# A change to a kernel

A Trainium2 kernel in raw Bass. Each change is traced through the code before it is run; then its result is given, and at the end why.

## The inputs

From the reference program:

~~~python
D_MODEL = 1024
BATCH = 1
SEQ = 256
DEPTH = 1
ATTN_GROUPS = ((128, 1), (512, 4), (2048, 16))
N_ATTN_GROUPS = len(ATTN_GROUPS)
ATTN_HEADS = 8
ATTN_HEAD_DIM = D_MODEL // 16
ATTN_GROUP_WIDTH = ATTN_HEADS * ATTN_HEAD_DIM
ATTN_QKV_WIDTH = N_ATTN_GROUPS * ATTN_GROUP_WIDTH
RET_HEADS = 4
RET_KEY_DIM = D_MODEL // 8
RET_VALUE_DIM = 2 * RET_KEY_DIM
RET_QK_WIDTH = RET_HEADS * RET_KEY_DIM
RET_V_WIDTH = RET_HEADS * RET_VALUE_DIM
RET_CHUNK = 128
N_BRANCHES = 2
IN_SPLITS = (ATTN_QKV_WIDTH, ATTN_QKV_WIDTH, ATTN_QKV_WIDTH,
             RET_QK_WIDTH, RET_QK_WIDTH, RET_V_WIDTH, RET_V_WIDTH,
             D_MODEL, D_MODEL)
IN_WIDTH = sum(IN_SPLITS)
N_EXPERT_GROUPS = 4
EXPERTS_PER_GROUP = 8
N_EXPERTS = N_EXPERT_GROUPS * EXPERTS_PER_GROUP
TOP_K_IN_GROUP = 2
EXPERT_FF = D_MODEL // 2
EPS = 1e-6
kernel_name = "hybrid_dilated_attn_retention_hmoe_block"
_drawn_inputs = setup_inputs
def setup_inputs(seed: int = 0) -> dict:
    key = jax.random.key(seed)
    ks = jax.random.split(key, 16)
    f32 = jnp.float32
    nrm = lambda k, shape, fan_in: jax.random.normal(k, shape, f32) * (fan_in ** -0.5)
    gain = lambda k, shape: 1.0 + 0.01 * jax.random.normal(k, shape, f32)
    return {
        "x": jax.random.normal(ks[0], (BATCH, SEQ, D_MODEL), f32),
        "g_mix": gain(ks[1], (DEPTH, D_MODEL)),
        "w_in": nrm(ks[2], (DEPTH, D_MODEL, IN_WIDTH), D_MODEL),
        "w_attn_branch": nrm(ks[3], (DEPTH, ATTN_GROUP_WIDTH, D_MODEL), ATTN_GROUP_WIDTH),
        "w_ret_branch": nrm(ks[4], (DEPTH, RET_V_WIDTH, D_MODEL), RET_V_WIDTH),
        "w_out": nrm(ks[5], (DEPTH, D_MODEL, D_MODEL), D_MODEL),
        "g_ffn": gain(ks[6], (DEPTH, D_MODEL)),
        "w_group_router": nrm(ks[7], (DEPTH, D_MODEL, N_EXPERT_GROUPS), D_MODEL),
        "b_group_router": 0.01 * jax.random.normal(ks[8], (DEPTH, N_EXPERT_GROUPS), f32),
        "w_expert_router": nrm(ks[9], (DEPTH, D_MODEL, N_EXPERTS), D_MODEL),
        "b_expert_router": 0.01 * jax.random.normal(ks[10], (DEPTH, N_EXPERTS), f32),
        "w_gate": nrm(ks[11], (DEPTH, N_EXPERTS, D_MODEL, EXPERT_FF), D_MODEL),
        "w_up": nrm(ks[12], (DEPTH, N_EXPERTS, D_MODEL, EXPERT_FF), D_MODEL),
        "w_down": nrm(ks[13], (DEPTH, N_EXPERTS, EXPERT_FF, D_MODEL), EXPERT_FF),
        "g_final": gain(ks[14], (D_MODEL,)),
    }
def setup_inputs(seed=0):
    import zlib
    import numpy as np
    out = dict(_drawn_inputs(seed))
    spreads = {}
    factors = {'b_group_router': 3.907, 'b_expert_router': 8.0, 'g_final': 33.124, 'g_ffn': 3.133}
    for name, (base, spread) in spreads.items():
        noise = np.random.default_rng([zlib.crc32(name.encode()), seed]).standard_normal(out[name].shape)
        drawn = base * np.exp(spread * noise) if base else spread * noise
        out[name] = __import__('jax').numpy.asarray(drawn.astype(out[name].dtype))
    for name, factor in factors.items():
        out[name] = (out[name] * factor).astype(out[name].dtype)
    return out
~~~

## The kernel

This version passes the check below. Parts that the changes do not touch are left out, as marked.

~~~python
from contextlib import ExitStack
import numpy as np
import concourse.bass as bass
from concourse import mybir
ALU = mybir.AluOpType
ACT = mybir.ActivationFunctionType
AX_X = mybir.AxisListType.X
F32 = mybir.dt.float32
F32R = mybir.dt.float32r
I32 = mybir.dt.int32
U32 = mybir.dt.uint32
BF16 = mybir.dt.bfloat16
P = 128
GROUPS = ((128, 1), (512, 4), (2048, 16))
HEADS = 8
HEAD_DIM = 64
RET_HEADS = 4
N_GROUPS = 4
PER_GROUP = 8
EPS = 1e-6
SLOTS = 32
TEAM = 4
MASKED = -1e30
def chain(eng, sem, base):
    count = [0]
    def link(ins):
        count[0] += 1
        ins.then_inc(sem, 1)
        eng.wait_ge(sem, base + count[0])
    return link, count
def hybrid_block(nc, x, g_mix, w_in, w_attn, w_ret, w_out, g_ffn, w_router, b_router,
                 w_gate, w_up, w_down, g_final, out):
    T, D = x.shape
    TT = T // P
    KT = D // P
    NG = len(GROUPS)
    AW = HEADS * HEAD_DIM
    RK = D // 8
    RV = 2 * RK
    E, _, FF = w_gate.shape
    FT = FF // P
    NP = E // TEAM
    PAIRS = HEADS // 2
    NR = N_GROUPS + E
    ROUNDS = T // SLOTS
    PASSES = ROUNDS * NP
    CH = 4
    HALF = D // 2
    assert TEAM * SLOTS == P
    assert TT == 2 and KT == 8 and RK == P and HALF == 512 and FT * P == 512 and E == N_GROUPS * PER_GROUP
    COL_Q, COL_K, COL_V = 0, NG * AW, 2 * NG * AW
    COL_RQ = 3 * NG * AW
    COL_RK = COL_RQ + RET_HEADS * RK
    COL_RV = COL_RK + RET_HEADS * RK
    COL_RG = COL_RV + RET_HEADS * RV
    COL_GA = COL_RG + RET_HEADS * RV
    COL_GR = COL_GA + D
# ... lines 58 to 67 left out
    x_v = x.rearrange("(a p) d -> p a d", p=P)
    out_v = out.rearrange("(a p) d -> p a d", p=P)
    with ExitStack() as ctx:
        def sb(name, shape, dt=F32):
            return ctx.enter_context(nc.sbuf_tensor(name, shape, dt))
        def sem(name):
            return ctx.enter_context(nc.semaphore(name))
        ps = ctx.enter_context(nc.psum_tensor("ps", [P, 8, 512], F32))
        RAW = 1024
        ring_at = -(-nc.sbuf_base // 32) * 32
        ring = sb("ring", [P, 6, 4096])
        split = nc.alloc_sbuf_tensor_at("split", [P, CH, 2, RAW], F32R, offset=ring_at + 4096 * 4)
# ... lines 80 to 83 left out
        xs = store[:, 0:TT * D].rearrange("p (a d) -> p a d", a=TT)
# ... lines 85 to 92 left out
        ident = sb("ident", [P, P])
        before = sb("before", [P, P], BF16)
# ... lines 95 to 98 left out
        mix_k = sb("mix_k", [P, KT])
# ... lines 100 to 109 left out
        ss = sb("ss", [P, 4, TT])
        ms = sb("ms", [P, 4, TT])
# ... lines 112 to 118 left out
        UC = [NG * T, NG * P]
        work_at = -(-nc.sbuf_base // 32) * 32
        work = sb("work", [P, 4 * (UC[0] + UC[1])])
        def carve(at):
            def take(n):
                at[0] += n
                return work[:, at[0] - n:at[0]]
            return take
        take = carve([0])
        probs = [take(UC[u // 2]) for u in range(4)]
        probsT = [take(UC[u // 2]) for u in range(4)]
        take = carve([0])
        junk = take(D)
        dist_i = take(T).bitcast(I32)
        resid_i = take(T).bitcast(I32)
        resid_f = take(T)
        dist = take(T)
        all_ones = take(P)
        spread = take(T).rearrange("p (a q) -> p a q", a=TT)
        roots = take(T)
        normed = hn[:, :, :, :].rearrange("p a k q -> p (a k q)").rearrange("p (k t) -> p k t", k=KT)
        take = carve([0])
        qkR = take(4 * T).rearrange("p (a t) -> p a t", a=4)
        attR = [take(3 * P) for _j in range(2)]
        vR, swish = (mid[:, a:a + TT * 2 * RV].rearrange("p (a n) -> p a n", a=TT) for a in (0, TT * 2 * RV))
        take = carve([3072])
        oR = take(TT * 2 * RV).rearrange("p (a n) -> p a n", a=TT)
        take = carve([0])
        merged = take(KT * T).rearrange("p (k t) -> p k t", k=KT)
        merged_lo = nc.alloc_sbuf_tensor_at("merged_lo", [P, KT, T], F32R, offset=work_at + 4 * KT * T)
        take = carve([0])
        x2 = take(TT * D).rearrange("p (a d) -> p a d", a=TT)
        h2T = take(KT * T).rearrange("p (k t) -> p k t", k=KT)
        take = carve([0])
# ... lines 153 to 158 left out
        take = carve([0])
        hidT = take(FT * P).rearrange("p (f s) -> p f s", f=FT)
        take = carve([KT * P])
# ... lines 162 to 193 left out
        order = sb("order", [1, 2, PASSES], I32)
        last_pass = sb("last_pass", [1, 1], I32)
        first_team = sb("first_team", [1, 1], I32)
        gatedT = sb("gatedT", [P, T])
        logitsT = gatedT[:, 0:P]
        started = nc.alloc_sbuf_tensor_at("started", [1, PASSES, NP], F32, offset=wr_at)[:, :, :]
        order_f = gatedT[0:1, 0:PASSES]
        begin_f = gatedT[0:1, PASSES:2 * PASSES]
        res = hn[:, :, :, :].rearrange("p a k q -> p a (k q)")
        s_x = [sem(f"s_x{t}") for t in range(TT)]
        s_gain = sem("s_gain")
        s_wr = sem("s_wr")
        s_gk = sem("s_gk")
        s_mix = sem("s_mix")
        dist_done, dil_done, bias_done = sem("dist_done"), sem("dil_done"), sem("bias_done")
        ones_done, spread_done, roots_psum, roots_ev, normed_done = (sem("ones_done"), sem("spread_done"), sem("roots_psum"),
                                                                     sem("roots_ev"), sem("normed_done"))
        wr_ready = sem("wr_ready")
        proj_done, x2_ev = sem("proj_done"), sem("x2_ev")
        raw_loaded = [sem(f"raw_loaded{s}") for s in range(CH)]
        hi_ready, lo_ready, chunk_used = sem("hi_ready"), sem("lo_ready"), sem("chunk_used")
        gate_loaded, up_loaded = sem("gate_loaded"), sem("up_loaded")
        down_loaded = sem("down_loaded")
        early = sem("early")
        order_chain, order_ready = sem("order_chain"), sem("order_ready")
        first_ready = sem("first_ready")
# ... lines 220 to 226 left out
        sq_done = sem("sq_done")
        ms_done = sem("ms_done")
# ... lines 229 to 270 left out
        GI = D // 256
        Q_RET = 3 * PAIRS
        TWOS = RET_HEADS // 2
        Q_GATE = Q_RET + 3 * TWOS
        Q_ATTN = Q_GATE + GI
        Q_WRET = Q_ATTN + PAIRS // CH
        Q_OUT = Q_WRET + 2 * RET_HEADS // CH
        QUADS = Q_OUT + KT // CH
        W_A, W_R, W_G, W_B = 2 * NG * P, 4 * RV, 2 * 512, D
        def raw(s, n):
            return ring[:, 0, s * RAW:s * RAW + n]
        def parts(s, n, steps, in_place=False):
            both = (high_part[:, s, 0:n], low_part[:, s, 0:n]) if in_place else (split[:, s, 0, 0:n], split[:, s, 1, 0:n])
            return [one.rearrange("p (k n) -> p k n", k=steps) for one in both]
        def is_in_place(Q):
            return isinstance(Q, int) and Q >= Q_GATE
        slots = [ring[:, s, :] for s in range(6)] + [oRT_slot[:, :], mid[:, :], store[:, :], hT_slot[:, :],
                                                         spare[:, :]]
        MERGED = ((0, 1), (1, 2), (2, 4), (4, 6), (6, 8))
        G_AT, U_AT, D_AT = (3, 4, 5, 10), (7, 0, 1, 2), (8, 9, 6)
        def final_pass(eng):
            return eng.value_load(last_pass[0:1, 0:1], min_val=NP - 1, max_val=PASSES - 1)
        def bank(b, n=512):
            return ps[:, b, 0:n]
        def banks(b, n=1024):
            return ps[:, b:b + 2, :].rearrange("p b n -> p (b n)")[:, 0:n]
        def s_cols(u):
            return (banks(4, UC[0]), banks(2, UC[0]), bank(6, UC[1]), bank(7, UC[1]))[u]
        block = ctx.enter_context(nc.Block())
        @block.sync
        def _(sp):
            for t in range(TT):
                sp.dma_start(xs[:, t, :], x_v[:, t, :]).then_inc(s_x[t], 16)
            def load_quad(Q, piece, after_use=False, fill=(None,) * CH):
                for s in range(CH):
                    if after_use:
                        sp.wait_ge(chunk_used, CH * Q + s + 1 - CH)
                    elif not isinstance(Q, int) or Q > 0:
                        sp.wait_ge(lo_ready, CH * Q + s + 1 - CH)
                    for m in range(2):
                        if isinstance(Q, int) and Q >= Q_ATTN and m == 1:
                            sp.sem_inc(raw_loaded[s], 16)
                        else:
                            sp.dma_start(*piece(s, m)).then_inc(raw_loaded[s], 16)
                    if fill[s] is not None:
                        slot, view, i = fill[s]
                        quarter(slot, view[:, bass.ds(i * 1024, 1024)], i)
            def columns_of(view, n_parts, width, i):
                def piece(s, m):
                    dst = raw(s, 2 * n_parts * width).rearrange("p (k g n) -> p k g n", k=2, g=n_parts)
                    return dst[:, m], view[:, 2 * s + m, :, bass.ds(i * width, width)]
                return piece
            def plain_columns(col, width, i):
                def piece(s, m):
                    dst = raw(s, 2 * width).rearrange("p (k n) -> p k n", k=2)
                    return dst[:, m], w_in_v[:, 2 * s + m, bass.ds(col + i * width, width)]
                return piece
            def full_rows(view, c):
                def piece(s, m):
                    return raw(s, D), view[:, c + s, :]
                return piece
            def quarter(slot, src, i):
                sp.dma_start(slots[slot][:, bass.ds(i * 1024, 1024)], src).then_inc(early, 16)
            def load_pair(i):
                load_quad(3 * i, columns_of(attn_v[0], NG, P, i))
                quarter(3, wg_v[0][:, bass.ds(i * 1024, 1024)], i)
                load_quad(3 * i + 1, columns_of(attn_v[1], NG, P, i))
                quarter(4, wg_v[1][:, bass.ds(i * 1024, 1024)], i)
                load_quad(3 * i + 2, columns_of(attn_v[2], NG, P, i))
                quarter(5, wg_v[2][:, bass.ds(i * 1024, 1024)], i)
                quarter(10, wg_v[3][:, bass.ds(i * 1024, 1024)], i)
# ... lines 342 to 344 left out
            sp.dma_start(gain[:, :], g_final.partition_broadcast(P)).then_inc(s_gain, 16)
            def first_home(at, end):
                sp.dma_start(d3_home[:, at:end], wd_v[3][:, at:end]).then_inc(early, 16)
            for i in range(TWOS):
                load_quad(Q_RET + 3 * i, columns_of(qk_v, 2, 2 * RK, i))
# ... lines 350 to 355 left out
            def expert(view, p, j):
                e = TEAM * p + j
                return view[e] if isinstance(e, int) else view[bass.ds(e, 1)].rearrange("e p n -> (e p) n")
            def load_whole(p, view, at, js, loaded):
                for j in js:
                    sp.dma_start(slots[at[j]], expert(view, p, j)).then_inc(loaded, 16)
# ... lines 362 to 378 left out
            def load_tail(p):
                sp.dma_start(d3_tail, expert(wd_v, p, 3)[:, 2 * D:4 * D]).then_inc(down_loaded, 16)
            def load_ups_downs(p, done):
                sp.wait_ge(up_done, done)
                load_whole(p, wu_v, U_AT, range(TEAM), up_loaded)
                sp.wait_ge(down_done[1], done)
                load_whole(p, wd_v, D_AT, (0, 1, 2), down_loaded)
                sp.dma_start(d3_home[:, :], expert(wd_v, p, 3)[:, 0:2 * D]).then_inc(down_loaded, 16)
                load_tail(p)
# ... lines 388 to 408 left out
            def team_of(n):
                return sp.value_load(order[0:1, 0, bass.ds(n, 1)], min_val=0, max_val=NP - 1)
# ... lines 411 to 422 left out
            def last_piece(j, at, n_words, loaded):
                if j < 3:
                    to = slots[D_AT[j]][:, at:at + n_words]
                else:
                    to = d3_home[:, at:at + n_words] if at < 2 * D else d3_tail[:, at - 2 * D:at - 2 * D + n_words]
                sp.dma_start(to, expert(wd_v, q, j)[:, at:at + n_words]).then_inc(loaded, 16)
# ... lines 429 to 435 left out
            for t in range(TT):
                for h in range(2):
                    sp.wait_ge(fin[t], h + 1)
                    cols = slice(h * HALF, (h + 1) * HALF)
                    sp.dma_start(out_v[:, t, cols], res[:, t, cols]).then_inc(s_out, 16)
            sp.wait_ge(s_out, 16 * TT * 2)
        @block.gpsimd
        def _(pool):
            link, _n = chain(pool, pool_chain, 0)
            link(pool.memset(ident[:, :], 0.0))
            pool.affine_select(out=ident[:, :], in_=ident[:, :], compare_op=ALU.not_equal, fill=1.0, base=0,
                               pattern=[[-1, P]], channel_multiplier=1).then_inc(const_ready, 1)
            pool.memset(half_neg[:, :], -0.5).then_inc(const_ready, 1)
            def inv_root(n):
                for t in range(TT):
                    pool.wait_ge(ms_done, TT * n + t + 1)
                    pool.tensor_tensor(out=rstd[:, n, t:t + 1], in0=ms[:, n, t:t + 1], in1=half_neg[:, 0:1],
                                       op=ALU.pow).then_inc(rstd_done, 1)
            pool.iota(dist_i[:, :], pattern=[[1, T]], base=-P, channel_multiplier=-1).then_inc(const_ready, 1)
            pool.iota(dist, pattern=[[1, T]], base=-P, channel_multiplier=-1,
                      allow_small_or_imprecise_dtypes=True).then_inc(dist_done, 1)
            link(pool.iota(age[:, :], pattern=[[1, T]], base=0, channel_multiplier=-1,
                           allow_small_or_imprecise_dtypes=True))
            pool.affine_select(out=age[:, 0:P], in_=age[:, 0:P], compare_op=ALU.is_ge, fill=-MASKED, base=0,
                               pattern=[[1, P]], channel_multiplier=-1).then_inc(age_done, 1)
            link(pool.memset(before[:, :], 1.0))
            pool.affine_select(out=before[:, :], in_=before[:, :], compare_op=ALU.is_gt, fill=0.0, base=0,
                               pattern=[[1, P]], channel_multiplier=-1).then_inc(const_ready, 1)
            pool.memset(ones[:, :], 1.0).then_inc(const_ready, 1)
            pool.iota(slot_ids[:, :], pattern=[[1, ROUNDS * SLOTS]], base=1, channel_multiplier=0,
                      allow_small_or_imprecise_dtypes=True).then_inc(const_ready, 1)
            pool.iota(rev_ids[:, :], pattern=[[-1, NR]], base=NR, channel_multiplier=0,
                      allow_small_or_imprecise_dtypes=True).then_inc(const_ready, 1)
            pool.iota(expert_ids[:, :], pattern=[[1, E]], base=0, channel_multiplier=0,
                      allow_small_or_imprecise_dtypes=True).then_inc(const_ready, 1)
            link(pool.memset(ident_b[:, :], 0.0))
            pool.affine_select(out=ident_b[:, :], in_=ident_b[:, :], compare_op=ALU.not_equal, fill=1.0, base=0,
                               pattern=[[-1, NP]], channel_multiplier=1).then_inc(const_ready, 1)
            pool.wait_ge(const_ready, 2)
            inv_root(0)
            for g, (window, _dil) in enumerate(GROUPS):
                if g == 0:
                    pool.wait_ge(dist_done, 1)
                else:
                    pool.wait_ge(dil_done, g)
                ins = pool.affine_select(out=bias_t[:, g, :], in_=dist if g == 0 else bias_t[:, g, :], compare_op=ALU.is_ge,
                                         fill=MASKED, base=P, pattern=[[-1, T]], channel_multiplier=1)
                if window < T:
                    link(ins)
                    ins = pool.affine_select(out=bias_t[:, g, :], in_=bias_t[:, g, :], compare_op=ALU.is_ge, fill=MASKED,
                                             base=window - P, pattern=[[1, T]], channel_multiplier=-1)
                ins.then_inc(bias_done, 1)
            for i in range(TWOS):
                pool.wait_ge(rvar, i + 1)
                pool.tensor_tensor(out=rstdR[:, :], in0=meanvar[:, :, 1], in1=half_neg[:, :],
                                   op=ALU.pow).then_inc(rrstd, 1)
            inv_root(1)
            inv_root(2)
        @block.scalar
        def _(act):
            act.dma_start(mix_k[:, :], g_mix.rearrange("(p k) -> p k", k=KT)).then_inc(s_mix, 16)
            def high(Q, s, n):
                act.wait_ge(raw_loaded[s], 32 * Q + 32)
                if not isinstance(Q, int) or Q > 0:
                    act.wait_ge(chunk_used, CH * Q + s + 1 - CH)
                high_of = high_part[:, s, 0:n] if is_in_place(Q) else split[:, s, 0, 0:n]
                act.activation(high_of, raw(s, n), ACT.Copy).then_inc(hi_ready, 1)
            for t in range(TT):
                act.wait_ge(s_x[t], 16)
                if t > 0:
                    act.wait_ge(sq_done, t)
                act.activation(junk, xs[:, t, :], ACT.Square, accum_out=ss[:, 0, t:t + 1]).then_inc(sq_done, 1)
            def normed_high(m):
                act.wait_ge(normed_done, 2 * m + 2)
                act.activation(hT[:, 0, 2 * m:2 * m + 2, :], normed[:, 2 * m:2 * m + 2, :], ACT.Copy).then_inc(hT_act, 1)
            high(0, 0, W_A)
            act.wait_ge(roots_psum, 1)
            act.activation(roots, bank(4, T), ACT.Copy).then_inc(roots_ev, 1)
            for m in range(CH):
                normed_high(m)
                if m < CH - 1:
                    high(0, m + 1, W_A)
            def attention(i, n_next):
                for s in range(CH):
                    high(3 * i + 1, s, W_A)
                act.wait_ge(chunk_used, CH * (3 * i + 1))
                act.activation(qT.rearrange("p g t -> p (g t)"), banks(0, NG * T), ACT.Copy,
                               scale=float(HEAD_DIM) ** -0.5).then_inc(aq_ev, 1)
                for s in range(CH):
                    high(3 * i + 2, s, W_A)
                for u in range(4):
                    act.wait_ge(as_ready, 4 * i + u + 1)
                    act.activation(probs[u], probs[u], ACT.Exp, bias=negmax[:, u:u + 1],
                                   accum_out=den[:, u:u + 1]).then_inc(ap_ready, 1)
                high(3 * i + 3, 0, n_next)
                for n, u in enumerate((0, 1)):
                    act.wait_ge(apt_done, 4 * i + n + 1)
                    act.activation(probsT[u], s_cols(u), ACT.Copy).then_inc(apt_act, 1)
                for s in range(1, CH):
                    high(3 * i + 3, s, n_next)
                act.wait_ge(aoT_done, i + 1)
                at = slice(i, i + 1) if isinstance(i, int) else bass.ds(i, 1)
                act.activation(oAT[:, 0, at, :].rearrange("p a t -> p (a t)"), bank(4, T), ACT.Copy).then_inc(aoT_hi, 1)
            with act.Fori(0, PAIRS - 1) as i:
                attention(i, W_A)
            attention(PAIRS - 1, W_R)
            def turned_high(i):
                act.wait_ge(roT_done, i + 1)
                act.activation(oRT[:, 0, 4 * i:4 * i + 4, :].rearrange("p a t -> p (a t)"), banks(4),
                               ACT.Copy).then_inc(roT_hi, 1)
            act.wait_ge(age_done, 1)
            for h in range(RET_HEADS):
                act.activation(decay[:, h, :], age[:, :], ACT.Exp,
                               scale=float(np.log1p(-2.0 ** (-5.0 - h)))).then_inc(decay_done, 1)
            for i in range(TWOS):
                for s in range(CH):
                    high(Q_RET + 1 + 3 * i, s, W_R)
                act.wait_ge(chunk_used, CH * (Q_RET + 1 + 3 * i))
                act.activation(qkR.rearrange("p a t -> p (a t)"), banks(0), ACT.Copy).then_inc(rqk_ev, 1)
                if i > 0:
                    turned_high(i - 1)
# ... lines 557 to 564 left out
                act.wait_ge(chunk_used, CH * (Q_RET + 2 + 3 * i))
                act.activation(vR.rearrange("p a t -> p (a t)"), banks(2), ACT.Copy).then_inc(rv_ev, 1)
                for s in range(CH):
                    if s == CH - 1:
# ... lines 569 to 589 left out
            def square_rows(t):
                act.wait_ge(sq_done, TT + t)
                act.wait_ge(x2_ev, 2 * t + 2)
                act.activation(hn[:, t, :, :].rearrange("p k q -> p (k q)"), x2[:, t, :], ACT.Square,
                               accum_out=ss[:, 1, t:t + 1]).then_inc(sq_done, 1)
# ... lines 595 to 610 left out
            def one_pass(n):
                act.wait_ge(gate_done, n + 1)
                act.activation(sg, bank(2), ACT.Silu).then_inc(silu_done, 1)
                act.wait_ge(hidT_done, n + 1)
                act.activation(hidT.rearrange("p f s -> p (f s)"), bank(0), ACT.Copy).then_inc(hidT_ev, 1)
                for h in range(2):
                    act.wait_ge(down_done[h], n + 1)
                    act.activation(yS[:, h * HALF:(h + 1) * HALF], bank(2 + h), ACT.Copy).then_inc(yS_ev[h], 1)
            one_pass(0)
            act.wait_ge(sched_ready, 2)
            with act.Fori(1, final_pass(act) + 1) as n:
                one_pass(n)
            def square_half(h, t):
                ins = act.activation(junk[:, h * HALF:(h + 1) * HALF], bank(4 + 2 * t + h), ACT.Square,
                                     accum_out=ss[:, 3 - h, t:t + 1])
                return ins
            act.wait_ge(sq_done, 2 * TT)
            for t in range(TT):
                act.wait_ge(stream_half, t + 1)
# ... lines 630 to 632 left out
            for t in range(TT):
                act.wait_ge(stream_done, t + 1)
                if t > 0:
                    act.wait_ge(sq_done, 2 * TT + t)
                square_half(1, t).then_inc(sq_done, 1)
            act.wait_ge(rstd_done, 2 * TT + 1)
            for h in range(2):
                cols = slice(h * HALF, (h + 1) * HALF)
                act.wait_ge(weighed[0], h + 1)
                act.activation(res[:, 0, cols], res[:, 0, cols], ACT.Copy, scale=rstd[:, 2, 0:1]).then_inc(fin[0], 1)
        @block.vector
        def _(dve):
            link, _n = chain(dve, dve_chain, 0)
            def low(Q, s, n):
                dve.wait_ge(hi_ready, CH * Q + s + 1)
                if is_in_place(Q):
                    dve.tensor_tensor(low_part[:, s, 0:n], raw(s, n), high_part[:, s, 0:n].bitcast(F32),
                                      ALU.subtract).then_inc(lo_ready, 1)
                else:
                    dve.tensor_tensor(split[:, s, 1, 0:n], raw(s, n), split[:, s, 0, 0:n].bitcast(F32),
                                      ALU.subtract).then_inc(lo_ready, 1)
            def permuted(ap):
                return ap.rearrange("q (p k) -> q k p", k=KT)
            for j in range(2):
                link(dve.memset(slope[:, j:j + 1], 2.0 ** (-8.0 * (j + 1) / HEADS)))
            dve.sem_inc(aoT_lo, 1)
            dve.memset(all_ones, 1.0).then_inc(ones_done, 1)
            dve.wait_ge(const_ready, 3)
            dve.wait_ge(dist_done, 1)
            for g in range(1, NG):
                link(dve.tensor_single_scalar(resid_i, dist_i, GROUPS[g][1] - 1, ALU.bitwise_and))
                link(dve.tensor_copy(resid_f, resid_i))
                dve.scalar_tensor_tensor(bias_t[:, g, :], resid_f, MASKED, dist, ALU.mult, ALU.add).then_inc(dil_done, 1)
                dve.wait_ge(dil_done, g)
            for t in range(TT):
                dve.wait_ge(sq_done, t + 1)
                dve.tensor_scalar(ms[:, 0, t:t + 1], ss[:, 0, t:t + 1], 1.0 / D, EPS, ALU.mult, ALU.add).then_inc(ms_done, 1)
                dve.wait_ge(rstd_done, t + 1)
                dve.tensor_scalar(spread[:, t, :], ident[:, :], rstd[:, 0, t:t + 1], None, ALU.mult).then_inc(spread_done, 1)
            dve.wait_ge(s_mix, 16)
            low(0, 0, W_A)
            dve.wait_ge(roots_ev, 1)
            def norm_columns(m):
                dve.wait_ge(hT_psum, 3 if m < 2 else 4)
                for k in (2 * m, 2 * m + 1):
                    dve.scalar_tensor_tensor(normed[:, k, :], ps[:, k // 2, (k % 2) * T:(k % 2 + 1) * T], mix_k[:, k:k + 1],
                                             roots, ALU.mult, ALU.mult).then_inc(normed_done, 1)
            def normed_low(m):
                dve.wait_ge(hT_act, m + 1)
                dve.tensor_tensor(hT[:, 1, 2 * m:2 * m + 2, :], normed[:, 2 * m:2 * m + 2, :],
                                  hT[:, 0, 2 * m:2 * m + 2, :].bitcast(F32), ALU.subtract).then_inc(hT_dve, 1)
            norm_columns(0)
            norm_columns(1)
            normed_low(0)
            low(0, 1, W_A)
            normed_low(1)
            norm_columns(2)
            low(0, 2, W_A)
            normed_low(2)
            norm_columns(3)
            low(0, 3, W_A)
            normed_low(3)
            dve.wait_ge(bias_done, NG)
            def attention(i, n_next):
                for s in range(CH):
                    low(3 * i + 1, s, W_A)
                for s in range(CH):
                    if s == 2:
                        dve.wait_ge(chunk_used, CH * (3 * i + 2))
                        dve.tensor_copy(kT.rearrange("p g t -> p (g t)"), banks(2, NG * T)).then_inc(ak_ev, 1)
                    low(3 * i + 2, s, W_A)
                def normalise(u):
                    dve.wait_ge(ap_ready, 4 * i + u + 1)
                    dve.reciprocal(rden[:, u:u + 1], den[:, u:u + 1]).then_inc(ap_rden, 1)
                    dve.wait_ge(ap_rden, 4 * i + u + 1)
                    dve.tensor_scalar(probs[u], probs[u], rden[:, u:u + 1], None, ALU.mult).then_inc(ap_norm, 1)
                for u in range(4):
                    span = T if u < 2 else P
                    dve.wait_ge(as_done, 4 * i + u + 1)
                    dve.scalar_tensor_tensor(probs[u].rearrange("p (g s) -> p g s", g=NG),
                                             bias_t[:, :, T - span:T], slope[:, u % 2:u % 2 + 1],
                                             s_cols(u).rearrange("p (g s) -> p g s", g=NG),
                                             ALU.mult, ALU.add).then_inc(as_chain, 1)
                    dve.wait_ge(as_chain, 4 * i + u + 1)
                    dve.tensor_reduce(negmax[:, u:u + 1], probs[u], AX_X, ALU.max, negate=True).then_inc(as_ready, 1)
                    if u == 2:
                        normalise(0)
                for u in range(1, 4):
                    normalise(u)
                dve.tensor_scalar(slope[:, :], slope[:, :], 2.0 ** (-16.0 / HEADS), None, ALU.mult).then_inc(slope_chain, 1)
                dve.wait_ge(chunk_used, CH * (3 * i + 3))
                dve.tensor_copy(vA.rearrange("p a g n -> p a (g n)"), ps[:, 0:2, 0:NG * P]).then_inc(av_ev, 1)
                for n, u in enumerate((2, 3)):
                    dve.wait_ge(apt_done, 4 * i + 2 + n + 1)
                    dve.tensor_copy(probsT[u], s_cols(u)).then_inc(apt_dve, 1)
                for s in range(CH):
                    low(3 * i + 3, s, n_next)
                dve.wait_ge(aoT_hi, i + 1)
                at = slice(i, i + 1) if isinstance(i, int) else bass.ds(i, 1)
                dve.tensor_tensor(oAT[:, 1, at, :].rearrange("p a t -> p (a t)"), bank(4, T),
                                  oAT[:, 0, at, :].bitcast(F32).rearrange("p a t -> p (a t)"),
                                  ALU.subtract).then_inc(aoT_lo, 1)
                dve.wait_ge(slope_chain, i + 1)
            with dve.Fori(0, PAIRS - 1) as i:
                attention(i, W_A)
            attention(PAIRS - 1, W_R)
            def turned_low(i):
                dve.wait_ge(roT_hi, i + 1)
                tiles = slice(4 * i, 4 * i + 4)
                dve.tensor_tensor(oRT[:, 1, tiles, :].rearrange("p a t -> p (a t)"), banks(4),
                                  oRT[:, 0, tiles, :].bitcast(F32).rearrange("p a t -> p (a t)"),
                                  ALU.subtract).then_inc(roT_lo, 1)
            for i in range(TWOS):
                n_next = W_R if i < TWOS - 1 else W_G
# ... lines 747 to 806 left out
            def weigh_branch(u):
                tiles = slice(*MERGED[u])
                b = MERGED[u][0] // 2
                if b < KT // 2 - 1:
                    dve.wait_ge(bR_done, b + 1)
                else:
                    dve.wait_ge(chunk_used, CH * (Q_WRET + 2))
                dve.tensor_tensor(gateR[:, tiles, :], ps[:, 0:KT // 2, :].rearrange("p b (c t) -> p (b c) t", c=2)[:, tiles, :],
                                  gateR[:, tiles, :], ALU.mult).then_inc(b_tmp, 1)
            def add_branch(u):
                tiles = slice(*MERGED[u])
                dve.wait_ge(b_tmp, u + 1)
                dve.tensor_tensor(merged[:, tiles, :], merged[:, tiles, :], gateR[:, tiles, :], ALU.add).then_inc(b_sum, 1)
            def merged_low(u):
                tiles = slice(*MERGED[u])
                dve.wait_ge(b_hi, u + 1)
                dve.tensor_tensor(merged_lo[:, tiles, :], merged[:, tiles, :], merged_hi[:, tiles, :].bitcast(F32),
                                  ALU.subtract).then_inc(b_ready, 1)
# ... lines 825 to 869 left out
            def per_row(k, n):
                return r1[:, k, :].unsqueeze(2).to_broadcast([P, TT, n])
# ... lines 872 to 902 left out
            def each(table, t, p):
                return table[:, t, bass.ds(TEAM * p, TEAM)].unsqueeze(2).to_broadcast([P, TEAM, SLOTS])
            def place_tokens(p, at):
                for t in range(TT):
                    dve.tensor_tensor(onehot[:, t, :].rearrange("p (j s) -> p j s", j=TEAM),
                                      slot_ids[:, bass.ds(at, SLOTS)].unsqueeze(1).to_broadcast([P, TEAM, SLOTS]),
                                      each(pos, t, p), ALU.is_equal).then_inc(P_built, 1)
            def weigh_tokens(p, n):
                dve.wait_ge(P_built, TT * n + TT)
                for t in range(TT):
                    dve.tensor_tensor(gated[:, t, :].rearrange("p (j s) -> p j s", j=TEAM),
                                      onehot[:, t, :].rearrange("p (j s) -> p j s", j=TEAM), each(gate, t, p),
                                      ALU.mult).then_inc(Pg_built, 1)
            def evict_part(u):
                dve.wait_ge(gather_part, u + 1)
                steps = slice(2 * u, 2 * u + 2)
                dve.tensor_tensor(xg[:, steps, :], bank(u % 2, 2 * P).rearrange("p (k s) -> p k s", k=2),
                                  gain_s[:, steps].unsqueeze(2).to_broadcast([P, 2, P]), ALU.mult).then_inc(xg_ev, 1)
            def evict_gather(n):
                for h in range(2):
                    dve.wait_ge(gather_done, 2 * n - 1 + h)
                    steps = slice(4 * h, 4 * h + 4)
                    dve.tensor_tensor(xg[:, steps, :], bank(h).rearrange("p (k s) -> p k s", k=4),
                                      gain_s[:, steps].unsqueeze(2).to_broadcast([P, 4, P]), ALU.mult).then_inc(xg_ev, 1)
            def finish_pass(n):
                dve.wait_ge(silu_done, n + 1)
                dve.wait_ge(up_done, n + 1)
                dve.tensor_tensor(hid, sg, bank(3), ALU.mult).then_inc(hid_ready, 1)
                dve.wait_ge(pgt_done, n + 1)
                dve.tensor_copy(gatedT[:, :], bank(1, T)).then_inc(pgt_ev, 1)
# ... lines 933 to 968 left out
            order_link(dve.tensor_reduce(order_f, started, AX_X, ALU.add))
            dve.tensor_scalar(order[:, 0, :], order_f, -1.0, None, ALU.add).then_inc(order_ready, 1)
            order_link(dve.tensor_tensor(started, started, begins, ALU.mult))
            order_link(dve.tensor_reduce(begin_f, started, AX_X, ALU.max))
# ... lines 973 to 984 left out
            def weigh(h, t):
                cols = slice(h * HALF, (h + 1) * HALF)
                dve.tensor_tensor(res[:, t, cols], bank(4 + 2 * t + h), gain[:, cols], ALU.mult).then_inc(weighed[t], 1)
            dve.wait_ge(s_gain, 16)
            for t in range(TT):
                dve.wait_ge(sq_half, t + 1)
                weigh(0, t)
                dve.tensor_scalar(ms[:, 3, t:t + 1], ss[:, 3, t:t + 1], 1.0 / D, EPS, ALU.mult, ALU.add).then_inc(ms_half, 1)
            for t in range(TT):
                dve.wait_ge(ms_half, t + 1)
                dve.wait_ge(sq_done, 2 * TT + t + 1)
                dve.scalar_tensor_tensor(ms[:, 2, t:t + 1], ss[:, 2, t:t + 1], 1.0 / D, ms[:, 3, t:t + 1],
                                         ALU.mult, ALU.add).then_inc(ms_done, 1)
                weigh(1, t)
            dve.wait_ge(rstd_done, 2 * TT + 2)
            for h in range(2):
                cols = slice(h * HALF, (h + 1) * HALF)
                dve.wait_ge(weighed[1], h + 1)
                dve.tensor_scalar(res[:, 1, cols], res[:, 1, cols], rstd[:, 2, 1:2], None, ALU.mult).then_inc(fin[1], 1)
        @block.tensor
        def _(pe):
            def mm(o, l, r, start, stop, shared=False):
                return pe.matmul(o, lhsT=l, rhs=r, start=start, stop=stop, skip_group_check=shared)
            def mm3(o, l, r, start):
                mm(o, l[0], r[0], start, False, True)
                mm(o, l[0], r[1], False, False, True)
                return mm(o, l[1], r[0], False, False, True)
            def unread(n):
                for _i in range(n):
                    mm(ps[:, 7, 0:P], ident[:, :], ident[:, :], True, True)
            def transpose_rows(t):
                pe.wait_ge(s_x[t], 16)
                rows_t = xs[:, t, :].rearrange("q (p k) -> q k p", k=KT)
                for k in range(KT):
                    at = (k % 2) * T + t * P
                    ins = pe.transpose(ps[:, k // 2, at:at + P], rows_t[:, k, :], ident[:, :])
                    if k in (3, 7):
                        ins.then_inc(hT_psum, 1)
            def quad(Q, n, steps, use, chunks=range(CH), in_place=False):
                for s in chunks:
                    pe.wait_ge(lo_ready, CH * Q + s + 1)
                    ins = use(s, parts(s, n, steps, in_place))
                    ins.then_inc(chunk_used, 1)
            def columns(n_tiles, b, w_words):
                def use(s, w):
                    for kk in range(2):
                        k = 2 * s + kk
                        for c in range(n_tiles):
                            o = ps[:, b + c // 2, (c % 2) * T:(c % 2 + 1) * T]
                            ins = mm3(o, [w[a][:, kk, c * P:(c + 1) * P] for a in range(2)],
                                      [hT[:, a, k, :] for a in range(2)], k == 0 and c % 2 == 0)
                    return ins
                return use
            def rows(outs, own_bank):
                def use(s, w, kks=range(2)):
                    for kk in kks:
                        k = 2 * s + kk
                        for t in range(TT):
                            ins = mm3(outs[t], [hT[:, a, k, t * P:(t + 1) * P] for a in range(2)],
                                      [w[a][:, kk, :] for a in range(2)], k == 0 and (own_bank or t == 0))
                    return ins
                return use
            pe.wait_ge(const_ready, 1)
            unread(6)
            transpose_rows(0)
            unread(2)
            transpose_rows(1)
            pe.wait_ge(ones_done, 1)
            for t in range(TT):
                pe.wait_ge(spread_done, t + 1)
                ins = mm(ps[:, 4, t * P:(t + 1) * P], all_ones, spread[:, t, :], True, True)
            ins.then_inc(roots_psum, 1)
            unread(8)
            pe.wait_ge(normed_done, 2)
            unread(10)
            with pe.Fori(0, PAIRS) as i:
                queries = columns(NG, 0, W_A)
                for s in range(CH):
                    pe.wait_ge(hT_dve, s + 1)
                    quad(3 * i, W_A, 2, queries, range(s, s + 1))
                quad(3 * i + 1, W_A, 2, columns(NG, 2, W_A))
                pe.wait_ge(aq_ev, i + 1)
                values = rows([bank(0, NG * P), bank(1, NG * P)], True)
                pe.wait_ge(lo_ready, CH * (3 * i + 2) + 1)
                values(0, parts(0, W_A, 2), range(1))
                pe.wait_ge(ak_ev, i + 1)
                pe.wait_ge(aoT_lo, i + 1)
                for t in (1, 0):
                    span = (t + 1) * P
                    for g in range(NG):
                        for j in range(2):
# ... lines 1076 to 1078 left out
                            if g == NG - 1:
                                ins.then_inc(as_done, 1)
                values(0, parts(0, W_A, 2), range(1, 2)).then_inc(chunk_used, 1)
                quad(3 * i + 2, W_A, 2, values, range(1, CH))
                for u in range(4):
# ... lines 1084 to 1100 left out
            def transpose_ret(i):
                pe.wait_ge(r_out, i + 1)
                if i == 0:
                    pe.wait_ge(aoT_lo, PAIRS + 1)
                else:
                    pe.wait_ge(roT_lo, i)
                for j in range(2):
                    for c in range(2):
                        for t in range(TT):
                            ins = pe.transpose(ps[:, 4 + j, c * T + t * P:c * T + (t + 1) * P],
                                               oR[:, t, j * RV + c * P:j * RV + (c + 1) * P], ident[:, :])
                ins.then_inc(roT_done, 1)
# ... lines 1113 to 1138 left out
            def branch(outs_from, c0, tile_of, oT, n_c, done):
                def use(s, w):
                    c = c0 + s
                    for j in range(KT):
                        ins = mm3(ps[:, outs_from + j // 2, (j % 2) * T:(j % 2 + 1) * T],
                                  [w[a][:, 0, j * P:(j + 1) * P] for a in range(2)],
                                  [oT[:, a, tile_of(c), :] for a in range(2)], c == 0 and j % 2 == 0)
                        if c == n_c - 1 and j % 2 == 1 and j < KT - 1:
                            ins.then_inc(done, 1)
                    return ins
                return use
# ... lines 1150 to 1158 left out
                def use(s, w):
                    j = j0 + s
                    pe.wait_ge(b_ready, sum(a <= j for a, _e in MERGED))
                    for t in range(TT):
                        for h in range(2):
                            tokens = slice(t * P, (t + 1) * P)
                            ins = mm3(ps[:, 4 + 2 * t + h, :], [merged_hi[:, j, tokens], merged_lo[:, j, tokens]],
                                      [w[a][:, 0, h * HALF:(h + 1) * HALF] for a in range(2)], j == 0)
                            if j == KT - 1 and 2 * t + h < 3:
                                ins.then_inc(proj_done, 1)
                    return ins
# ... lines 1170 to 1189 left out
            def begin_sum(t, h):
                mm(ps[:, 4 + 2 * t + h, :], ident[:, :], x2[:, t, h * HALF:(h + 1) * HALF], True, False, True)
# ... lines 1192 to 1206 left out
            def scatter(h, t):
                return mm(ps[:, 4 + 2 * t + h, :], gatedT[:, t * P:(t + 1) * P], yS[:, h * HALF:(h + 1) * HALF],
                          False, False, True)
            def team(b, w, steps, left, cols, n_steps):
                for k in steps:
                    for j in range(TEAM):
                        rows_j = slice(j * SLOTS, (j + 1) * SLOTS)
                        ins = mm(ps[rows_j, b, :], left[:, k, rows_j], w[j][k][:, cols], k == 0, k == n_steps - 1)
                return ins
            def steps_of(home, n_words, n):
                return [home[:, k * n_words:(k + 1) * n_words] for k in range(n)]
# ... lines 1218 to 1223 left out
                def gather(steps, width):
                    for k in steps:
                        for t in range(TT):
                            ins = mm(ps[:, k // width % 2, k % width * P:(k % width + 1) * P], hn[:, t, k, :], onehot[:, t, :],
                                     t == 0, t == TT - 1)
                    return ins
                def gates(steps):
                    return team(2, w_gate, steps, xg, slice(0, FF), KT)
# ... lines 1232 to 1302 left out
_OUT = (1, 256, 1024)
def kernel(x, g_mix, w_in, w_attn_branch, w_ret_branch, w_out, g_ffn, w_group_router, b_group_router,
# ... lines 1305 to 1324 left out
    aps = {n: nc.dram_tensor(f"in_{n}", arrays[f"in_{n}"].shape, mybir.dt.from_np(arrays[f"in_{n}"].dtype),
                             kind="ExternalInput").ap() for n in given}
    out = nc.dram_tensor("out_0", _OUT[1:], F32, kind="ExternalOutput").ap()
# ... lines 1328 to 1331 left out
~~~

## The check

Each version is built for the chip and then run in the instruction-level simulator with its race detector on. The run must end, and the outputs must be finite and agree with the reference within bounds. A version can fail by a data race, a semaphore race, a deadlock, NaN or inf, wrong values, a read of memory that it has not written, or a refusal by the build. The simulator fills memory that was never written with NaN and refuses most reads of bytes that still belong to an earlier tile. The race detector takes semaphore waits and drains, with what follows from them, as order. Queue order serves between TensorE's matmuls and transposes, except in the row-tile case below; on another engine it does not order a compute instruction's write after an earlier compute instruction's read, whatever the distance. It also counts as data races, when nothing orders them, two engines on one PSUM bank and 32-partition quadrant, reads included; two matmuls from different row tiles of one tiling mode into one bank and quadrant; and two Pool instructions in which different Q7 cores both read or both write the same 16 partitions, the cores being counted from each operand's start partition. A wait on an engine's compute instruction covers its earlier compute instructions. Most reads of SBUF or PSUM bytes last written under another tensor's name are refused, padding included.

## Change 1, to the kernel above

~~~diff
--- before.py
+++ after.py
@@ -200,7 +200,8 @@
         order_f = gatedT[0:1, 0:PASSES]
         begin_f = gatedT[0:1, PASSES:2 * PASSES]
         res = hn[:, :, :, :].rearrange("p a k q -> p a (k q)")
-        s_x = [sem(f"s_x{t}") for t in range(TT)]
+        s_x = [[sem(f"s_x{t}{h}") for h in range(2)] for t in range(TT)]
+        sq_begin, ms_begin, lo_pool = sem("sq_begin"), sem("ms_begin"), sem("lo_pool")
         s_gain = sem("s_gain")
         s_wr = sem("s_wr")
         s_gk = sem("s_gk")
@@ -286,6 +287,7 @@
             return isinstance(Q, int) and Q >= Q_GATE
         slots = [ring[:, s, :] for s in range(6)] + [oRT_slot[:, :], mid[:, :], store[:, :], hT_slot[:, :],
                                                          spare[:, :]]
+        X_BANK = (2, 3, 5, 6)
         MERGED = ((0, 1), (1, 2), (2, 4), (4, 6), (6, 8))
         G_AT, U_AT, D_AT = (3, 4, 5, 10), (7, 0, 1, 2), (8, 9, 6)
         def final_pass(eng):
@@ -300,7 +302,9 @@
         @block.sync
         def _(sp):
             for t in range(TT):
-                sp.dma_start(xs[:, t, :], x_v[:, t, :]).then_inc(s_x[t], 16)
+                for h in range(2):
+                    cols = slice(h * HALF, (h + 1) * HALF)
+                    sp.dma_start(xs[:, t, cols], x_v[:, t, cols]).then_inc(s_x[t][h], 16)
             def load_quad(Q, piece, after_use=False, fill=(None,) * CH):
                 for s in range(CH):
                     if after_use:
@@ -485,6 +489,10 @@
                     ins = pool.affine_select(out=bias_t[:, g, :], in_=bias_t[:, g, :], compare_op=ALU.is_ge, fill=MASKED,
                                              base=window - P, pattern=[[1, T]], channel_multiplier=-1)
                 ins.then_inc(bias_done, 1)
+            for s in (1, 2):
+                pool.wait_ge(hi_ready, s + 1)
+                pool.tensor_tensor(out=split[:, s, 1, 0:W_A], in0=raw(s, W_A), in1=split[:, s, 0, 0:W_A].bitcast(F32),
+                                   op=ALU.subtract).then_inc(lo_pool, 1)
             for i in range(TWOS):
                 pool.wait_ge(rvar, i + 1)
                 pool.tensor_tensor(out=rstdR[:, :], in0=meanvar[:, :, 1], in1=half_neg[:, :],
@@ -501,20 +509,26 @@
                 high_of = high_part[:, s, 0:n] if is_in_place(Q) else split[:, s, 0, 0:n]
                 act.activation(high_of, raw(s, n), ACT.Copy).then_inc(hi_ready, 1)
             for t in range(TT):
-                act.wait_ge(s_x[t], 16)
-                if t > 0:
-                    act.wait_ge(sq_done, t)
-                act.activation(junk, xs[:, t, :], ACT.Square, accum_out=ss[:, 0, t:t + 1]).then_inc(sq_done, 1)
+                for h, (part, done) in enumerate(((3, sq_begin), (0, sq_done))):
+                    act.wait_ge(s_x[t][h], 16)
+                    if t > 0:
+                        act.wait_ge(done, t)
+                    cols = slice(h * HALF, (h + 1) * HALF)
+                    act.activation(junk[:, cols], xs[:, t, cols], ACT.Square,
+                                   accum_out=ss[:, part, t:t + 1]).then_inc(done, 1)
             def normed_high(m):
                 act.wait_ge(normed_done, 2 * m + 2)
                 act.activation(hT[:, 0, 2 * m:2 * m + 2, :], normed[:, 2 * m:2 * m + 2, :], ACT.Copy).then_inc(hT_act, 1)
             high(0, 0, W_A)
             act.wait_ge(roots_psum, 1)
             act.activation(roots, bank(4, T), ACT.Copy).then_inc(roots_ev, 1)
-            for m in range(CH):
-                normed_high(m)
-                if m < CH - 1:
-                    high(0, m + 1, W_A)
+            normed_high(0)
+            high(0, 1, W_A)
+            high(0, 2, W_A)
+            normed_high(1)
+            normed_high(2)
+            high(0, 3, W_A)
+            normed_high(3)
             def attention(i, n_next):
                 for s in range(CH):
                     high(3 * i + 1, s, W_A)
@@ -665,31 +679,39 @@
                 dve.scalar_tensor_tensor(bias_t[:, g, :], resid_f, MASKED, dist, ALU.mult, ALU.add).then_inc(dil_done, 1)
                 dve.wait_ge(dil_done, g)
             for t in range(TT):
+                dve.wait_ge(sq_begin, t + 1)
+                dve.tensor_scalar(ms[:, 3, t:t + 1], ss[:, 3, t:t + 1], 1.0 / D, EPS, ALU.mult, ALU.add).then_inc(ms_begin, 1)
+                dve.wait_ge(ms_begin, t + 1)
                 dve.wait_ge(sq_done, t + 1)
-                dve.tensor_scalar(ms[:, 0, t:t + 1], ss[:, 0, t:t + 1], 1.0 / D, EPS, ALU.mult, ALU.add).then_inc(ms_done, 1)
+                dve.scalar_tensor_tensor(ms[:, 0, t:t + 1], ss[:, 0, t:t + 1], 1.0 / D, ms[:, 3, t:t + 1],
+                                         ALU.mult, ALU.add).then_inc(ms_done, 1)
                 dve.wait_ge(rstd_done, t + 1)
                 dve.tensor_scalar(spread[:, t, :], ident[:, :], rstd[:, 0, t:t + 1], None, ALU.mult).then_inc(spread_done, 1)
             dve.wait_ge(s_mix, 16)
-            low(0, 0, W_A)
             dve.wait_ge(roots_ev, 1)
             def norm_columns(m):
                 dve.wait_ge(hT_psum, 3 if m < 2 else 4)
                 for k in (2 * m, 2 * m + 1):
-                    dve.scalar_tensor_tensor(normed[:, k, :], ps[:, k // 2, (k % 2) * T:(k % 2 + 1) * T], mix_k[:, k:k + 1],
-                                             roots, ALU.mult, ALU.mult).then_inc(normed_done, 1)
+                    dve.scalar_tensor_tensor(normed[:, k, :], ps[:, X_BANK[m], (k % 2) * T:(k % 2 + 1) * T],
+                                             mix_k[:, k:k + 1], roots, ALU.mult, ALU.mult).then_inc(normed_done, 1)
             def normed_low(m):
                 dve.wait_ge(hT_act, m + 1)
                 dve.tensor_tensor(hT[:, 1, 2 * m:2 * m + 2, :], normed[:, 2 * m:2 * m + 2, :],
                                   hT[:, 0, 2 * m:2 * m + 2, :].bitcast(F32), ALU.subtract).then_inc(hT_dve, 1)
+            def low_of_pool(s):
+                dve.wait_ge(lo_pool, s)
+                dve.wait_ge(lo_ready, s)
+                dve.sem_inc(lo_ready, 1)
             norm_columns(0)
+            low(0, 0, W_A)
+            normed_low(0)
             norm_columns(1)
-            normed_low(0)
-            low(0, 1, W_A)
+            low_of_pool(1)
+            norm_columns(2)
             normed_low(1)
-            norm_columns(2)
-            low(0, 2, W_A)
+            norm_columns(3)
+            low_of_pool(2)
             normed_low(2)
-            norm_columns(3)
             low(0, 3, W_A)
             normed_low(3)
             dve.wait_ge(bias_done, NG)
@@ -1013,11 +1035,12 @@
                 for _i in range(n):
                     mm(ps[:, 7, 0:P], ident[:, :], ident[:, :], True, True)
             def transpose_rows(t):
-                pe.wait_ge(s_x[t], 16)
+                for h in range(2):
+                    pe.wait_ge(s_x[t][h], 16)
                 rows_t = xs[:, t, :].rearrange("q (p k) -> q k p", k=KT)
                 for k in range(KT):
                     at = (k % 2) * T + t * P
-                    ins = pe.transpose(ps[:, k // 2, at:at + P], rows_t[:, k, :], ident[:, :])
+                    ins = pe.transpose(ps[:, X_BANK[k // 2], at:at + P], rows_t[:, k, :], ident[:, :])
                     if k in (3, 7):
                         ins.then_inc(hT_psum, 1)
             def quad(Q, n, steps, use, chunks=range(CH), in_place=False):
@@ -1054,9 +1077,9 @@
                 pe.wait_ge(spread_done, t + 1)
                 ins = mm(ps[:, 4, t * P:(t + 1) * P], all_ones, spread[:, t, :], True, True)
             ins.then_inc(roots_psum, 1)
-            unread(8)
+            unread(6)
             pe.wait_ge(normed_done, 2)
-            unread(10)
+            unread(5)
             with pe.Fori(0, PAIRS) as i:
                 queries = columns(NG, 0, W_A)
                 for s in range(CH):
~~~

### Trace

1. Hunks in order.
 - Semaphores: `s_x` becomes a 2x2 list; `sq_begin`, `ms_begin`, `lo_pool` are new (five more in all).
 - `X_BANK = (2, 3, 5, 6)`.
 - sync: each x tile loads as two 512-column halves.
 - gpsimd: two subtracts for chunks 1 and 2 of quad 0, into `split[:, s, 1, 0:768]`.
 - scalar: squares by halves into rows 3 and 0 of `ss`; `high` and `normed_high` reordered.
 - vector: mean square in two parts, `low`, `norm_columns`, `normed_low` reordered, `low_of_pool` added.
 - tensor: transposes wait for both halves and go to `X_BANK`; `unread` counts shrink.

2. Loads. `xs[:, t, cols]` for h=0 and 1 covers columns 0 to 511 and 512 to 1023, each with its own semaphore reaching 16. The squares wait `s_x[t][h]` for exactly the half that they read. `rows_t` strides by KT over the whole row, so every transpose touches both halves; `transpose_rows` waits for both. Any use of `s_x` in left-out lines is not visible and is not guessed at.

3. Squares by hand. t=0, h=0: writes `junk[:, 0:512]` and `ss[:, 3, 0]`, `sq_begin`=1. h=1: `junk[:, 512:1024]`, `ss[:, 0, 0]`, `sq_done`=1. t=1, h=0 waits `sq_begin` 1 before rewriting the first half of junk; h=1 waits `sq_done` 1 before rewriting the second. `sq_done` still ends at 2, so `square_rows` waiting `TT + t` keeps its base.

4. Mean square. DVE waits `sq_begin` t+1, writes `ms[:, 3, t]` = ss3/D + EPS, waits `ms_begin` t+1, waits `sq_done` t+1, then writes `ms[:, 0, t]` = ss0/D + ms3. EPS enters once. The wait on `ms_begin` matters, because the Trainium skill's Vector engine page states that DRAIN does not make a same-engine read after write safe. `ms_done` gives 1 and 2, as `inv_root(0)` expects.

5. Does the early use of row 3 clash with the late use (`ss[:, 3 - h]` with h=0, and `ms[:, 3]` with `ms_half`)? The early DVE read of `ss[:, 3, t]` is complete at `ms_begin`, which DVE waits on, and ACT later waits on `normed_done`, a later DVE increment. The early read of `ms[:, 3, t]` ends at `ms_done`, which Pool awaits before `rstd_done`, which DVE awaits. Both reuses are therefore ordered. Rows 3 exist: both tensors are `[P, 4, TT]`.

6. PSUM. Transposes k=0..7 go to banks 2,2,3,3,5,5,6,6. `roots` takes bank 4 and `unread` bank 7, so nothing else shares these banks at that time. `hT_psum` rises after k=3 and k=7: 2 after t=0, 3 when banks 2 and 3 are full, 4 when 5 and 6 are. `norm_columns(m)` waits 3 for m=0,1 (banks 2,3) and 4 for m=2,3 (banks 5,6); its index `X_BANK[m]` matches `X_BANK[k // 2]`.

7. Could PE write a bank that DVE still reads? Now `normed_low(0)` raises `hT_dve` to 1 before `norm_columns(1)` runs. PE then begins `columns(NG, 0, W_A)`, whose tiles c=0,1,2 land in banks 0,0,1. DVE is reading banks 3, 5, 6 at that point: disjoint. Banks 2 and 3 are written by quad 1, after PE has waited `hT_dve` 4, raised by `normed_low(3)`, which follows all `norm_columns`. Banks 5 and 6 (scores) come later still. ACT's read of bank 4 is behind `roots_ev`, which DVE awaited before `normed_done`. With the former banks 0 to 3 the new order would have collided; the new list removes that. Bank 0 at k=0, c=0 has start, clearing the bank's bits; c=1 overwrites, and c=2 starts bank 1.

8. Queue cycle check. DVE: norm0 (`normed_done` 2). ACT: high(0,0), roots, normed_high(0) needs 2, so `hT_act` 1; high(0,1) gives `hi_ready` 2; high(0,2) gives 3. DVE: low(0,0) needs `hi_ready` 1, giving `lo_ready` 1; normed_low(0) needs `hT_act` 1; norm1 gives 4. low_of_pool(1) needs `lo_pool` 1, hence `hi_ready` 2: available. norm2 gives 6; normed_low(1) needs `hT_act` 2, which needs `normed_done` 4. norm3 gives 8; low_of_pool(2) needs `hi_ready` 3. normed_low(2) needs `hT_act` 3 with `normed_done` 6. low(0,3) needs `hi_ready` 4 after normed_high(2). normed_low(3) needs `normed_done` 8. No cycle appears.

9. Does Pool reach its subtracts? Before them it does `inv_root(0)`, fed by `ms_done`, and the biases, those after g = 0 fed by `dil_done` from the start of the DVE stream; the scalar highs of chunks 1 and 2, which its subtracts need, do not wait on Pool beyond `rstd_done` through the roots. Pool then waits `hi_ready` 2 and 3. The later `rvar` waits come after. No circle closes.

10. Are the `lo_ready` counts unambiguous? low(0,0) gives 1. low_of_pool(1) waits `lo_pool` 1 and `lo_ready` 1, then `sem_inc` makes 2. low_of_pool(2) waits 2 and 2, makes 3. low(0,3) is issued after that and makes 4. The Trainium skill's PSUM page warns that an increment on a sequencer instruction does not signal completion of earlier engine work. Here the explicit waits on `lo_pool` and on the engine-attached increment of `low` cover exactly that gap. Every value has one source, and the total is still 4.

11. Users of the Pool result. PE waits `lo_ready` s+1 before `parts(s, ...)`: 2 for chunk 1, which follows `lo_pool` 1. The sync queue reloads raw chunk s for quad 1 at `lo_ready` s+1, so after Pool's read. ACT's next `high` into `split[:, s, 0]` waits `chunk_used` s+1, which PE raises after that wait. DVE's next low waits for that high. All close transitively.

12. Pool operand legality. `raw`, both halves of `split`: SBUF, 128 partitions from 0, 768 fp32-size elements; GPSIMD cannot access PSUM, and none is used. Each Q7 core stays on its own 16 partitions. Output is written under the name `split`, which PE reads. Input 1 is `hi_ready`-ordered under the same name. The Trainium skill does not say whether Pool treats an F32R output specially; the subtraction itself is the same formula as `low`. Five semaphores are small against the 256 on the core, of which some are reserved, though the full count is partly unseen.

13. `unread` writes only bank 7, untouched by readers until scores, which PE itself overwrites later; fewer of them changes no value.

14. Weighing. No printed line leaves an unordered access, an ambiguous count or a cycle. The riskiest new access is Pool's write of `split[:, s, 1]` read by PE, closed by `dve.wait_ge(lo_pool, s)` before `dve.sem_inc(lo_ready, 1)`. The remaining doubts are Pool's F32R output and unseen uses of `s_x`. The forecast is a pass.

Verdict before the run: it passes the check (chance of passing: 84 in 100).

### Result

The version passed the check. It also gave the right result on a Trainium2 chip.

## Why change 1 passed

A near version was refused by the build:

~~~text
AssertionError: scalar_tensor_tensor: in0 and in1 cannot both be in PSUM; an instruction reads at most one non-scalar input from PSUM (copy one to SBUF first)
  line 1347, in kernel: hybrid_block(nc, out=out, **aps)
  line 654, in hybrid_block: @block.vector
  line 701, in _: norm_columns(0)
  line 692, in norm_columns: dve.scalar_tensor_tensor(normed[:, k, :], ps[:, X_BANK[m], (k % 2) * T:(k % 2 + 1) * T],
~~~

From that version to this one:

~~~diff
--- before.py
+++ after.py
@@ -136,4 +136,5 @@
         all_ones = take(P)
         spread = take(T).rearrange("p (a q) -> p a q", a=TT)
+        roots = take(T)
         normed = hn[:, :, :, :].rearrange("p a k q -> p (a k q)").rearrange("p (k t) -> p k t", k=KT)
         take = carve([0])
@@ -207,6 +208,6 @@
         s_mix = sem("s_mix")
         dist_done, dil_done, bias_done = sem("dist_done"), sem("dil_done"), sem("bias_done")
-        ones_done, spread_done, roots_psum, normed_done = (sem("ones_done"), sem("spread_done"), sem("roots_psum"),
-                                                           sem("normed_done"))
+        ones_done, spread_done, roots_psum, roots_ev, normed_done = (sem("ones_done"), sem("spread_done"), sem("roots_psum"),
+                                                                     sem("roots_ev"), sem("normed_done"))
         wr_ready = sem("wr_ready")
         proj_done, x2_ev = sem("proj_done"), sem("x2_ev")
@@ -520,4 +521,6 @@
                 act.activation(hT[:, 0, 2 * m:2 * m + 2, :], normed[:, 2 * m:2 * m + 2, :], ACT.Copy).then_inc(hT_act, 1)
             high(0, 0, W_A)
+            act.wait_ge(roots_psum, 1)
+            act.activation(roots, bank(4, T), ACT.Copy).then_inc(roots_ev, 1)
             normed_high(0)
             high(0, 1, W_A)
@@ -686,10 +689,10 @@
                 dve.tensor_scalar(spread[:, t, :], ident[:, :], rstd[:, 0, t:t + 1], None, ALU.mult).then_inc(spread_done, 1)
             dve.wait_ge(s_mix, 16)
-            dve.wait_ge(roots_psum, 1)
+            dve.wait_ge(roots_ev, 1)
             def norm_columns(m):
                 dve.wait_ge(hT_psum, 3 if m < 2 else 4)
                 for k in (2 * m, 2 * m + 1):
                     dve.scalar_tensor_tensor(normed[:, k, :], ps[:, X_BANK[m], (k % 2) * T:(k % 2 + 1) * T],
-                                             mix_k[:, k:k + 1], bank(4, T), ALU.mult, ALU.mult).then_inc(normed_done, 1)
+                                             mix_k[:, k:k + 1], roots, ALU.mult, ALU.mult).then_inc(normed_done, 1)
             def normed_low(m):
                 dve.wait_ge(hT_act, m + 1)
@@ -698,4 +701,5 @@
             def low_of_pool(s):
                 dve.wait_ge(lo_pool, s)
+                dve.wait_ge(lo_ready, s)
                 dve.sem_inc(lo_ready, 1)
             norm_columns(0)
~~~

The riskiest place is the column norm, `norm_columns`. Its `scalar_tensor_tensor` takes `ps[:, X_BANK[m], ...]` from PSUM, so its other tensor input must not be in PSUM. The lines that keep this are `act.activation(roots, bank(4, T), ACT.Copy).then_inc(roots_ev, 1)`, which puts the inverse roots in SBUF, and the operand `roots` behind `dve.wait_ge(roots_ev, 1)`. The near version waited `roots_psum` and passed `bank(4, T)` directly, and the message refuses exactly that: "in0 and in1 cannot both be in PSUM". The rule comes from the message and from the Trainium skill's PSUM page, which adds that the chip reads the second such input as zeros without an error.

The other exposed places also hold. Moving the transposes to banks 2, 3, 5, 6 keeps `norm_columns` off banks 0 and 1, where PE starts `queries` once `hT_dve` is 1. `low_of_pool` waits `lo_pool` and `lo_ready` before its `sem_inc`, so each value of `lo_ready` has one source. The near version also lacked `dve.wait_ge(lo_ready, s)`, but the build stopped first; what that omission alone does is not run.

The trace in hindsight. The forecast was right. Steps 7, 8 and 10 decided it: banks, queue order and `lo_ready` counts recount correctly. The count in step 1, "(five more in all)", holds too: `s_x` grows from 2 to 4 and three names are new, so 2 + 3 = 5. Step 12 uses the same number. Step 6 checked banks and indices but did not test the two tensor inputs of `scalar_tensor_tensor` against the PSUM rule, the point on which the near version was refused. The result settles the doubt of step 12 about Pool's F32R output, and that of step 2 about left-out uses of `s_x`; both rested on unseen facts.

To carry over. When a change edits a Vector instruction that takes two tensor inputs and one is in PSUM, check where the other lives: at most one may be in PSUM, and the read of a copy to SBUF must be ordered after the copy, as the wait on `roots_ev` does here.
